# A change to a kernel

A Trainium2 kernel in Tile. Each change is traced through the code before it is run; then its result is given, and at the end why.

## The inputs

From the reference program:

~~~python
D_MODEL = 1024
BATCH = 1
SEQ = 256
DEPTH = 2
HEAD_DIM = 64
A_Q_HEADS = 8
A_KV_HEADS = 2
A_GROUP = A_Q_HEADS // A_KV_HEADS
WINDOW = 128
BLOCK = 128
ROPE_THETA = 500000.0
ROPE_DIM = HEAD_DIM // 4
A_WIDTH = A_Q_HEADS * HEAD_DIM
KV_WIDTH = A_KV_HEADS * HEAD_DIM
B_GROUPS = 8
B_GROUP_DIM = 64
B_WIDTH = B_GROUPS * B_GROUP_DIM
CHUNK = 128
EVEN_IN_WIDTH = A_WIDTH + 2 * KV_WIDTH + 2 * B_WIDTH
EVEN_MIX_WIDTH = A_WIDTH + B_WIDTH
POOL_WINDOWS = (2, 4, 8, 16)
POOL_GROUPS = len(POOL_WINDOWS)
POOL_WIDTH = D_MODEL
POOL_GROUP_DIM = POOL_WIDTH // POOL_GROUPS
MEM_LEN = 256
X_HEADS = 4
X_HEAD_DIM = D_MODEL // X_HEADS
N_EXPERTS = 16
N_EXPERT_GROUPS = 4
EXPERTS_PER_GROUP = N_EXPERTS // N_EXPERT_GROUPS
TOP_K = 2
D_EXPERT = D_MODEL // 2
ALPHA = (2.0 * DEPTH) ** 0.25
BETA = (8.0 * DEPTH) ** -0.25
LN_EPS = 1e-5
GRID_W = 64
CTX_LEN = 256
N_MIXERS = 3
Q_BLOCK = 128
ROPE_BASE = 10000.0
NORM_EPS = 1e-6
DIFF_DH = 64
DIFF_HEADS = D_MODEL // (2 * DIFF_DH)
def setup_inputs(seed=0):
    out = dict(first_inputs(seed))
    for name, value in second_inputs(seed + 1).items():
        if name != "x":
            out[name + "_2"] = value
    return out
def setup_inputs(seed=0):
    import zlib
    import numpy as np
    out = dict(_drawn_inputs(seed))
    spreads = {}
    factors = {'l0_sinks': 8.0,
     'l0_sgu_ln_b': 5.392,
     'ada_b_2': 3.25,
     'norm1_g_2': 8.0,
     'norm2_g_2': 6.848,
     'diff_q_norm_2': 8.0,
     'diff_k_norm_2': 8.0,
     'diff_lambda_q1_2': 64.0,
     'diff_lambda_k1_2': 64.0,
     'diff_lambda_q2_2': 8.0,
     'diff_lambda_k2_2': 8.0,
     'diff_subln_2': 8.0,
     'gqa_q_norm_2': 8.0,
     'gqa_k_norm_2': 8.0}
    for name, (base, spread) in spreads.items():
        noise = np.random.default_rng([zlib.crc32(name.encode()), seed]).standard_normal(out[name].shape)
        drawn = base * np.exp(spread * noise) if base else spread * noise
        out[name] = jnp.asarray(drawn.astype(out[name].dtype))
    for name, factor in factors.items():
        out[name] = (out[name] * factor).astype(out[name].dtype)
    return out
~~~

## The kernel

This version passes the check below. Parts that the changes do not touch are left out, as marked.

~~~python
import math
from contextlib import ExitStack
import numpy as np
import concourse.bass as bass
import concourse.tile as tile
from concourse import mybir
F32 = mybir.dt.float32
F32R = mybir.dt.float32r
I32 = mybir.dt.int32
AF = mybir.ActivationFunctionType
OP = mybir.AluOpType
AX = mybir.AxisListType.X
# ... lines 13 to 17 left out
SLOTS = 64
# ... lines 19 to 26 left out
def _axial(n_tokens, head_dim):
# ... lines 28 to 30 left out
    half = head_dim // 2
# ... lines 32 to 80 left out
        for nh in range(2):
# ... lines 82 to 109 left out
        for s, nm in enumerate("gb"):
# ... lines 111 to 132 left out
        for nm in ("gate", "up"):
# ... lines 134 to 176 left out
def _build(nc, tc, A, out, ctx, order, plan):
    V, S, T, G = nc.vector, nc.scalar, nc.tensor, nc.gpsimd
# ... lines 179 to 181 left out
    def big(shape, dt, nm):
        return bp.tile(shape, dt, tag="big", name=nm, bufs=8)
    def q4(shape, dt, nm):
        return bp.tile(shape, dt, tag="q4", name=nm, bufs=7)
    def s2(shape, dt, nm):
        return bp.tile(shape, dt, tag="s2", name=nm, bufs=8)
    def xt_(nm):
        return bp.tile([128, 1024], F32, tag="x", name=nm, bufs=4)
    def sm(n, nm, dt=F32):
        return sp.tile([128, n], dt, tag="sm" if n <= 8 else "sm2", name=nm, bufs=24 if n <= 8 else 12)
    def mm(shape, nm="mm", tag="A"):
        return pp.tile(shape, F32, tag=tag, name=nm, bufs=3)
    def tp(shape, nm="tp", tag="tp"):
        return pp.tile(shape, F32, tag=tag, name=nm, bufs=2 if tag == "tp" else 3)
# ... lines 196 to 198 left out
    ident = cst[:, C_ID:C_ID + 128]
# ... lines 200 to 202 left out
    def split(hi, lo, src, E=V, H=None):
        (H.tensor_copy if H else S.copy)(hi, src)
        E.tensor_sub(lo, src, hi.bitcast(F32))
# ... lines 206 to 213 left out
    class Stream:
        used, split, loaded, limit, lo, age, whole = 0, 0, 0, 2, (V, V), 0, 2
# ... lines 216 to 275 left out
    W.ready, W.raws, W.held = [], [], []
    def mm3(ps, sh, sl, mh, ml, start, stop_):
        T.matmul(ps, sh, mh, start=start, stop=False)
        T.matmul(ps, sh, ml, start=False, stop=False)
        T.matmul(ps, sl, mh, start=False, stop=stop_)
    def rsqrt(v, n, nm, V=V):
# ... lines 282 to 297 left out
    def tm_half(pss, ts_, xh, xl, halves, k0, nk, width=512):
# ... lines 299 to 306 left out
        pss = [mm([128, 512], f"{name}{t}", tag) for t in range(T_)]
# ... lines 308 to 315 left out
        ps = mm([128, 2, 256], nm)
# ... lines 317 to 362 left out
    def add_ln(idx, x_old, wname, xh, xl, nm, before, between, after, mid=None):
        gb = ln_gb(idx, nm)
        tt = big([128, 2, 1024], F32, nm + "tt")
        st = [sm(16, nm + "st") for _ in range(2)]
        pss, hs = ln_first(tt, st, x_old, wname, xh, xl, mid)
# ... lines 368 to 380 left out
    def ln_acc(tt, st, x_old, t, nh, ps, mid=None):
# ... lines 382 to 386 left out
    def ln_first(tt, st, x_old, wname, xh, xl, mid=None):
        pss = tm_w(wname, (0, 1), xh, xl, mid=mid)
        for t in range(2):
            ln_acc(tt, st, x_old, t, 0, pss[t])
        pss = [mm([128, 512], f"{wname}n{t}", "B") for t in range(2)]
# ... lines 392 to 394 left out
    def add_ln_router(l, x_old, wname, xh, xl, nm):
        gb = ln_gb(3 * l + 1, nm)
        tt = big([128, 2, 1024], F32, nm + "tt")
        st = [sm(16, nm + "st") for _ in range(2)]
        pss, hs = ln_first(tt, st, x_old, wname, xh, xl)
        zh, zl = big([128, 2, 1024], F32R, "zh"), big([128, 2, 1024], F32R, "zl")
# ... lines 401 to 403 left out
        def turn(t, kq):
            p = ps_T[t, kq] = tp([128, 4, 128])
            for i in range(4):
                k = 4 * kq + i
                T.transpose(p[:, i], tt[:, t, k * 128:(k + 1) * 128], ident)
        def turned(t, kq):
            split(th[:, 4 * kq:4 * kq + 4, t * 128:t * 128 + 128], tl[:, 4 * kq:4 * kq + 4, t * 128:t * 128 + 128],
                  ps_T.pop((t, kq)))
        def logits(t):
            for i, s in enumerate((th, tl)):
# ... lines 414 to 416 left out
        def unit(t):
# ... lines 418 to 420 left out
            S.copy(zh[:, t], tt[:, t])
        def rest():
            unit(1)
            for t in range(2):
                G.tensor_sub(zl[:, t], tt[:, t], zh[:, t].bitcast(F32))
            for t in range(2):
                for i, op in enumerate((OP.mult, OP.add)):
                    G.tensor_tensor(tt[:, t], tt[:, t], gb[:, i], op=op)
        ps_T = {}
        S.activation(gb, gb, AF.Copy, scale=ALPHA)
# ... lines 431 to 435 left out
        stats.append(ln_moments(nm, st[0]))
# ... lines 437 to 444 left out
        pl = mm([128, 2, 32], "logit", "B")
# ... lines 446 to 448 left out
        stats.append(ln_moments(nm, st[1]))
# ... lines 450 to 454 left out
        for t, (m, r) in enumerate(stats):
# ... lines 456 to 458 left out
        return tt, zh, zl, lg, rest
# ... lines 460 to 464 left out
    def ada_half(l, j, r, tag):
        w = W.get(f"ada{l}", 2 * j + r, True)
        if r == 0:
            ada_rows.append(mm([128, 512], "ada", tag))
        ps = ada_rows[0]
# ... lines 470 to 475 left out
        row = s2([128, 512], F32, "adar")
        S.copy(row, ps)
        def finish():
            p = mm([128, 4, 128], "adat", tag)
            for b in range(4):
                T.transpose(p[:, b], row[:, b * 128:b * 128 + 128], ident)
# ... lines 482 to 490 left out
        ada_ends.append(finish)
    def ada_gain(l, half):
        a = ada[l][:, 3 * half + 1]
        g = prm[:, (P_N1, P_N2)[half] + 8 * l:(P_N1, P_N2)[half] + 8 * l + 8]
        for c in range(2):
            V.scalar_tensor_tensor(a[:, c], a[:, c], 1.0, g, op0=OP.add, op1=OP.mult)
    def ada_gate(l, half, tag):
        p = mm([128, 128], "gT", tag)
        T.transpose(p[:16], ada[l][:, 3 * half + 2].rearrange("p x k -> p (x k)"), ident)
        gr = s2([128, 128], F32, "gr")
        V.tensor_copy(gr[:16], p[:16])
        G.dma_start(gscr[l][half], gr[:16])
    def gate_row(l, i, c):
        g = q4([128, 1024], F32, "gate") if i == 0 else big([128, 2, 1024], F32, "gate")[:, 0]
# ... lines 505 to 509 left out
    def ada_go(n=1, tag="A"):
# ... lines 511 to 521 left out
    def load_mem(E=V, H=None):
        h, l = big([128, 8, 256], F32R, "memTh"), big([128, 8, 256], F32R, "memTl")
        raw = W.get("memT", 0, True)
        for q in range(4):
            src = raw[q // 2][:, 512 * (q % 2):512 * (q % 2) + 512].rearrange("p (k c) -> p k c", k=2)
            split(h[:, 2 * q:2 * q + 2], l[:, 2 * q:2 * q + 2], src, E, H)
# ... lines 528 to 533 left out
    else:
        W.used = W.split = W.loaded = 1
# ... lines 536 to 539 left out
        for q in range(4):
            c = slice(512 * q, 512 * q + 512)
            nc.sync.dma_start(rx[:, c], A["xT"][:, c])
            nc.sync.dma_start(rwk[:, c], A["w_in0"][0][:, c])
        for q in range(4):
            d, c = (slice(None), slice(2 * q, 2 * q + 2)), slice(512 * (q % 2), 512 * (q % 2) + 512)
            split(xh[d], xl[d], rxv[d])
            hi, lo = wkv[q // 2]
            split(hi[:, c], lo[:, c], rwk[:, 512 * q:512 * q + 512])
    pkv = [mm([128, 256], f"pkv{t}", "B") for t in range(2)]
    tm_half(pkv, (0, 1), fmt(xh), fmt(xl), wkv, 0, 8, 256)
    W.load(2)
    nc.sync.dma_start(posi, A["pos"])
    nc.sync.dma_start(cst, A["cst"])
# ... lines 554 to 567 left out
    V.tensor_tensor(rc, rc, ang, op=OP.max)
# ... lines 569 to 571 left out
    V0 = s2([128, 2, 256], F32, "V0")
    qks = []
    for t in range(2):
        V0v = V0[:, t].rearrange("p (h d e) -> p h d e", h=2, d=2)
        vsrc = pkv[t][:, 128:].rearrange("p (h e) -> p h e", h=2)
        for d in range(2):
            S.copy(V0v[:, :, d], vsrc)
        qk = q4([128, 12, 64], F32, "qk")
        V.tensor_copy(qk[:, 8:10], pkv[t][:, :128].rearrange("p (h e) -> p h e", h=2))
        qks.append(qk)
    pq = tm_w("w_in0", (1, 2), fmt(xh), fmt(xl))
    msk = q4([128, 1024], F32, "msk")[:, :M_N]
    nc.sync.dma_start(msk, A["msk"])
    nc.sync.dma_start(prm, A["prm"])
    nc.sync.dma_start(rows, A["rows"][:, :R_LAM].to_broadcast([128, R_LAM]))
    kds = []
    for t in range(2):
        qk = qks[t]
        S.copy(qk[:, :8].rearrange("p h e -> p (h e)"), pq[t])
        cb = rc[:, 8 * t:8 * t + 8][:, None, :].to_broadcast([128, 10, 8])
        sb = rs[:, 8 * t:8 * t + 8][:, None, :].to_broadcast([128, 10, 8])
        ra, rb = s2([128, 10, 2, 8], F32, "ra"), s2([128, 10, 2, 8], F32, "rb")
# ... lines 594 to 598 left out
        kd = s2([128, 2, 2, 64], F32, "kd")
        for d in range(2):
            V.tensor_copy(kd[:, :, d], qk[:, 8:10])
        kds.append(kd)
    ug = q4([128, 2, 8, 64], F32, "ug")
    pbu = tm_w("w_in0", (3, 4), fmt(xh), fmt(xl))
    wg = q4([128, 8, 128], F32, "wg")
    nc.sync.dma_start(wg, A["sguwT"].rearrange("p (g t) -> p g t", g=8))
    rw = s2([128, 128], F32, "rwraw")
    nc.sync.dma_start(rw, A["router"])
    qkT = big([128, 6, 256], F32, "qkT")
    for t in range(2):
        for half in range(2):
            n = 4 if half == 0 else 2
            p = tp([128, 4, 128])
            for i in range(n):
                src = qks[t][:, 2 * i:2 * i + 2].rearrange("p h e -> p (h e)") if half == 0 else \
                    kds[t][:, i].rearrange("p d e -> p (d e)")
                T.transpose(p[:, i], src, ident)
            S.copy(qkT[:, 4 * half:4 * half + n, t * 128:(t + 1) * 128], p[:, :n])
# ... lines 619 to 622 left out
    for t in range(2):
        W_ = (1 + t) * 128
        Sc = big([128, 8, 256], F32, "Sc")
        for hp in range(4):
            ps = mm([128, 2, 256], "sc", "B")
            h0 = 4 * (hp // 2) + hp % 2
            b = slice((hp % 2) * 64, (hp % 2) * 64 + 64)
# ... lines 630 to 638 left out
        V.tensor_tensor(m, m, sink, op=OP.max)
# ... lines 640 to 644 left out
        Scs.append(Sc)
        dens.append((den, es))
# ... lines 647 to 652 left out
    vt = q4([128, 2, 8, 64], F32, "vt")
    trio = cp.tile([128, 2, 128], F32R, name="trio")
    S.copy(trio, msk[:, M_TRI:M_TRI + 256].rearrange("p (a b) -> p a b", a=2))
    rwhl, rwgb, raff = [], [], []
    for l in range(2):
        hl, gb = cp.tile([128, 8, 32], F32R, name=f"rwhl{l}"), s2([128, 8, 32], F32, "rwgb")
# ... lines 659 to 662 left out
        split(hl[:, :, :16], hl[:, :, 16:], gb[:, :, :16], G, G)
        rwhl.append(hl)
        rwgb.append(gb)
    def router_affine():
        for l in range(2):
            ps = mm([128, 32], "raff", "B")
# ... lines 669 to 673 left out
            raff.append(r)
# ... lines 675 to 683 left out
    def mem_k(l, j, kT):
        ps = fm_chunk(f"xk{l}", j, memh, meml, "memk")
        S.copy(kT[:, 2 * j:2 * j + 2], ps)
    def mem_v(l, nh, vm):
        pss = [mm([128, 512], f"memv{t}") for t in range(2)]
        for i in range(2):
# ... lines 690 to 692 left out
            if i == 1:
                for t in range(2):
                    S.copy(vm[:, t, nh * 512:nh * 512 + 512], pss[t])
# ... lines 696 to 703 left out
    vg = q4([128, 8, 2, 64], F32, "vg")
    units = [(0, 0, 0), (0, 1, 0), (1, 0, 0), (1, 0, 1), (1, 1, 0), (1, 1, 1)]
    PTs, po0 = {}, {}
    def turn0(u):
        t, kh, kc = units[u]
        p = tp([128, 4, 128])
        for i in range(4):
            T.transpose(p[:, i], Scs[t][:, kh * 4 + i, kc * 128:(kc + 1) * 128], ident)
        PTs[u] = s2([128, 4, 128], F32, "PT0")
        S.copy(PTs[u], p)
    def values0(u):
        t, kh, kc = units[u]
        if kc == 0:
            po0[t, kh] = mm([128, 4, 128], "a0", "B")
        po = po0[t, kh]
        T.matmul(po, V0[:, kc, kh * 128:(kh + 1) * 128], PTs[u], start=kc == 0, stop=kc == t)
        if kc == t:
            for o in range(2):
                b = slice(o * 64, o * 64 + 64)
                d = (b, slice(2 * kh, 2 * kh + 2), slice(t * 128, t * 128 + 128))
                split(mh[d], ml[d], po[b, o::2])
    def gate_norm():
# ... lines 726 to 729 left out
        V.tensor_reduce(mu, vf, axis=AX, op=OP.add)
        V.tensor_scalar_mul(mu, mu, 1.0 / 64)
        V.tensor_tensor(vf, vf, bc(mu), op=OP.subtract)
        sq = q4([128, 16, 64], F32, "sq")
        S.activation(sq, vf, AF.Square)
        yield
        V.tensor_reduce(var, sq, axis=AX, op=OP.add)
        V.tensor_scalar(var, var, 1.0 / 64, LN_EPS, op0=OP.mult, op1=OP.add)
        r = rsqrt(var, 16, "sgr")
        V.tensor_tensor(vf, vf, bc(r), op=OP.mult)
        yield
        V.tensor_tensor(vt, vt, gb(0), op=OP.mult)
# ... lines 742 to 749 left out
    sg_gb = q4([128, 2, 512], F32, "sggb")
    nc.sync.dma_start(sg_gb, A["sguln"].to_broadcast([128, 1024]).rearrange("p (a b) -> p a b", a=2))
# ... lines 752 to 758 left out
    for t in range(2):
        nc.sync.dma_start(x[t], A["x"][t])
# ... lines 761 to 769 left out
    pmx = [mm([128, 4, 2, 64], "pmx", "B") for _ in range(2)]
# ... lines 771 to 773 left out
    for t in range(2):
        for q in range(2):
            u = ug[:, t, 4 * q:4 * q + 4]
            tmp = s2([128, 4, 64], F32, "gtmp")
# ... lines 778 to 780 left out
    def gate_T():
        for t in range(2):
            p = tp([128, 4, 128])
            uf = ug[:, t].rearrange("p g c -> p (g c)")
            for i in range(4):
                T.transpose(p[:, i], uf[:, i * 128:(i + 1) * 128], ident)
            d = (slice(None), slice(4, 8), slice(t * 128, t * 128 + 128))
            split(mh[d], ml[d], p)
    V.memset(csil, 0.0)
    S.activation(csil[:, :, :2], prm[:, P_C:P_C + 16].rearrange("p (k c) -> p k c", c=2), AF.Silu)
    def cross(l, x, xh, xl, kT, vm, mid):
        qT = big([128, 8, 256], F32, "xqT")
        for j in range(4):
            ps = fm_chunk(f"xq{l}", j, xh, xl, "xq")
            S.copy(qT[:, 2 * j:2 * j + 2], ps)
# ... lines 796 to 799 left out
        for t in range(2):
            ts_ = slice(t * 128, t * 128 + 128)
            mx, sums = sm(4, "xmx"), sm(4, "xsum")
            for hp in range(2):
                ps = mm([128, 2, 256], "xs", "B")
# ... lines 805 to 810 left out
                P = Ps[t, hp] = s2([128, 2, 256], F32, "xP")
# ... lines 812 to 820 left out
        for t in range(2):
            ts_ = slice(t * 128, t * 128 + 128)
            for hp in range(2):
                p = tp([128, 2, 2, 128])
                for mc in range(2):
                    for i in range(2):
                        T.transpose(p[:, mc, i], Ps[t, hp][:, i, mc * 128:mc * 128 + 128], ident)
                for mc in range(2):
                    (S.copy if mc else V.tensor_copy)(PT[:, mc, 2 * hp:2 * hp + 2, ts_], p[:, mc])
        W.ahead()
        oh, ol = big([128, 8, 256], F32R, "xoh"), big([128, 8, 256], F32R, "xol")
        for h in range(4):
            ps = mm([128, 2, 256], "xo", "B")
# ... lines 834 to 837 left out
            split(oh[:, 2 * h:2 * h + 2], ol[:, 2 * h:2 * h + 2], ps)
        return add_ln_router(l, x, f"xo{l}", fmt(oh), fmt(ol), f"ln2_{l}")
    def exp_exact(e, d, n):
        kf, r, p, sc = (sm(n, "ex" + c) for c in "krps")
        V.tensor_scalar(kf, d, 1.44269504088896341, 12582912.0, op0=OP.mult, op1=OP.add)
# ... lines 843 to 848 left out
        V.tensor_scalar(sc.bitcast(I32), kf, 127.0, 8388608.0, op0=OP.add, op1=OP.mult)
        V.scalar_tensor_tensor(e, p, 1.0, sc, op0=OP.add, op1=OP.mult)
    def gather(l, k, ps, zh, zl, P, dst):
        ks = slice(k * 128, k * 128 + 128)
        for i, z in enumerate((zh, zl)):
            for t in range(2):
                T.matmul(ps, z[:, t, ks], P[:, t], start=i + t == 0, stop=i + t == 2)
        c = P_LN + 16 * (3 * l + 1) + k
        S.activation(dst, ps, AF.Identity, scale=prm[:, c:c + 1], bias=prm[:, c + 8:c + 9])
    def route(l, x):
        tt, zh, zl, lg, rest = x
# ... lines 860 to 866 left out
        V.tensor_reduce(mx, r3(lg), axis=AX, op=OP.max)
# ... lines 868 to 872 left out
        V.tensor_reduce(den, r3(e), axis=AX, op=OP.add)
        V.reciprocal(den, den)
        V.tensor_tensor(r3(sc), r3(e), b16(den), op=OP.mult)
        V.tensor_tensor(r3(bi), r3(sc), rows[:, None, R_BIAS:R_BIAS + 16].to_broadcast([128, 2, 16]), op=OP.add)
        ada_go(2)
        gt, eq = s2([128, 8, 4, 4], F32, "rgt"), s2([128, 8, 4, 4], F32, "req")
# ... lines 879 to 881 left out
        V.tensor_tensor(gt, b_o, b_s, op=OP.is_gt)
        V.tensor_tensor(eq, b_o, b_s, op=OP.is_equal)
        V.tensor_tensor(eq, eq, tri4, op=OP.mult)
        V.tensor_tensor(gt, gt, eq, op=OP.add)
        rank, sel, bs, gs = sm(32, "rank"), sm(32, "sel"), sm(32, "bs"), sm(8, "gs")
        V.tensor_reduce(g4(rank), gt, axis=AX, op=OP.add)
        V.tensor_scalar(sel, rank, 2.0, None, op0=OP.is_lt)
        V.tensor_tensor(bs, bi, sel, op=OP.mult)
        V.tensor_reduce(gs, g4(bs), axis=AX, op=OP.add)
        gm, ge, gsel = sm(2, "gm"), sm(8, "ge"), sm(8, "gsel", F32R)
        gs2, ge2, gsel2 = (a.rearrange("p (t g) -> p t g", t=2) for a in (gs, ge, gsel))
        b4 = lambda a: a[:, :, None].to_broadcast([128, 2, 4])
        V.tensor_reduce(gm, gs2, axis=AX, op=OP.max)
        for t in range(2):
            V.scalar_tensor_tensor(ge2[:, t], gs2[:, t], gm[:, t:t + 1], cst[:, C_DESC:C_DESC + 4],
                                   op0=OP.is_equal, op1=OP.mult)
        V.tensor_reduce(gm, ge2, axis=AX, op=OP.max)
        V.tensor_tensor(gsel2, ge2, b4(gm), op=OP.is_equal)
        W.limit = 0
        esel = sm(32, "esel", F32R)
        V.tensor_tensor(g4(esel), g4(sel), gsel.bitcast(F32)[:, :, None].to_broadcast([128, 8, 4]), op=OP.mult)
        pos = mm([128, 32], "pos", "B")
        tri, one = trio[:, 0], trio[:, 1]
        T.matmul(pos[:, :16], tri, esel[:, :16], start=True, stop=True)
        T.matmul(pos[:, 16:], one, esel[:, :16], start=True, stop=False)
        T.matmul(pos[:, 16:], tri, esel[:, 16:], start=False, stop=True)
        tot = mm([128, 16], "tot", "A")
        for t in range(2):
            T.matmul(tot, one, esel[:, 16 * t:16 * t + 16], start=t == 0, stop=t == 1)
        eself = esel.bitcast(F32)
        ofi, ofint = sm(1, "ofi"), cp.tile([128, 1], I32, name=f"ofint{l}")
        V.tensor_reduce(ofi, tot, axis=AX, op=OP.max)
        V.tensor_scalar(ofint, ofi, SLOTS + 0.5, None, op0=OP.is_gt)
        pm = sm(32, "posm")
        V.scalar_tensor_tensor(pm, pos, 1.0, eself, op0=OP.add, op1=OP.mult)
        ada_end()
        Pm = [q4([128, 2, 512], F32R, "Pm") for _ in range(2)]
        for h in range(2):
            for t in range(2):
                e0 = 16 * t + 8 * h
                V.tensor_tensor(Pm[h][:, t].rearrange("p (e s) -> p e s", e=8),
                                iota[:, None, :SLOTS].to_broadcast([128, 8, SLOTS]),
                                pm[:, e0:e0 + 8][:, :, None].to_broadcast([128, 8, SLOTS]), op=OP.is_equal)
        def weights():
            comb, cd = sm(32, "comb"), sm(2, "cd")
            V.tensor_tensor(comb, sc, eself, op=OP.mult)
            V.tensor_reduce(cd, r3(comb), axis=AX, op=OP.add)
# ... lines 929 to 934 stand in the diff
            for k in ks:
                gather(l, k, mm([128, 512], "gat", tags[k % 2]), zh, zl, Pm[h], xg[h][k // 4][:, k % 4])
        W.limit = 2
        W.load(len(order))
        gather_half(0, range(8))
        return xg, gather_half, Pm, comb, tt
    def hidden_T(hm):
        p = tp([128, 4, 128])
        for i in range(4):
            T.transpose(p[:, i], hm[:, i * 128:(i + 1) * 128], ident)
        hT = s2([128, 4, 128], F32, "hT")
        S.copy(hT, p)
        return hT
    def gated(pg, pu, cgc):
        sg, hm = s2([128, 512], F32, "sg"), s2([128, 512], F32, "hm")
        S.activation(sg, pg, AF.Silu)
        V.scalar_tensor_tensor(hm, pu, cgc, sg, op0=OP.mult, op1=OP.mult)
        return hm
    def out_split(po):
        oh, ol = q4([128, 1024], F32R, "oh"), q4([128, 1024], F32R, "ol")
        for nh in range(2):
            c = slice(nh * 512, nh * 512 + 512)
            split(oh[:, c], ol[:, c], po[nh])
        return oh, ol
    def scatter(oh, ol, lhs, tt, t, tags=("tp", "B")):
        for nh in range(2):
            c = slice(nh * 512, nh * 512 + 512)
            ps = tp([128, 512], "sct", tags[nh])
            T.matmul(ps, lhs, oh[:, c], start=True, stop=False)
            T.matmul(ps, lhs, ol[:, c], start=False, stop=True)
            V.tensor_add(tt[:, t, c], tt[:, t, c], ps)
    def overflow(l, ofint, pm, weights, tt, zh, zl):
        if plan:
            return
        v0 = nc.values_load(ofint[:1, 0:1], min_val=0, max_val=1)
        with tc.If(v0 > 0):
            comb = weights()
            both = s2([128, 16, 4], F32, "both")
            for i, s in enumerate((pm, comb)):
                V.tensor_copy(both[:, :, 2 * i:2 * i + 2], s.rearrange("p (t e) -> p e t", t=2))
            G.dma_start(lists[l].rearrange("a p c -> p a c"), both.rearrange("p (a s) c -> p a (s c)", s=2))
            with tc.For_i(0, 8, 1) as pair:
                px = sm(8, "px")
                nc.sync.dma_start(px, lists[l][bass.ds(pair, 1)].rearrange("a p c -> (a p) c"))
                for s in range(2):
                    for r in range(2):
                        beyond(l, pair, s, px[:, 4 * s:4 * s + 4], SLOTS + 128 * r, tt, zh, zl)
    def beyond(l, pair, half, px, first, tt, zh, zl):
        ps_, P2 = sm(2, "ps"), s2([128, 2, 128], F32R, "P2")
# ... lines 984 to 990 stand in the diff
        for t in range(2):
            T.matmul(pc2[:, :1], P2[:, t].bitcast(F32), px[:, 2 + t:3 + t], start=t == 0, stop=t == 1)
        cg2 = sm(1, "cg2")
        V.tensor_copy(cg2, pc2[:, :1])
        p = tp([128, 4, 128])
        for t in range(2):
            T.transpose(p[:, t], P2[:, t].bitcast(F32), ident)
        PT2 = s2([128, 2, 128], F32R, "PT2")
        S.copy(PT2, p[:, :2])
        def chunk(nm, c):
            d = raw2[c % 2]
            nc.sync.dma_start(d, A[f"{nm}{l}"][bass.ds(pair, 1), c, :, 1024 * half:1024 * half + 1024]
                              .rearrange("a p n -> (a p) n"))
            return d
        both = big([128, 2, 1024], F32, "raw2")
        raw2 = both[:, 0], both[:, 1]
        pss = []
        for nm in ("gate", "up"):
            ps = mm([128, 512], "p" + nm[0])
            for c in range(4):
                w = chunk(nm, c)
                for kk in range(2):
                    k = 2 * c + kk
                    T.matmul(ps, x2[:, k], w[:, kk * 512:kk * 512 + 512], start=k == 0, stop=k == 7)
            pss.append(ps)
        hT = hidden_T(gated(*pss, cg2))
        po = [mm([128, 512], f"po{nh}", "B") for nh in range(2)]
        for k in range(4):
            w = chunk("down", k)
            for nh in range(2):
                T.matmul(po[nh], hT[:, k], w[:, nh * 512:nh * 512 + 512], start=k == 0, stop=k == 3)
        oh, ol = out_split(po)
        for t in range(2):
            scatter(oh, ol, PT2[:, t], tt, t)
    def moe(l, x, hooks):
        xg, gather_half, Pm, comb, tt = route(l, x)
        PT = [q4([128, 4, 2, 128], F32R, "PmT") for _ in range(2)]
        hm, hT, o = {}, {}, {}
        def first(p, nm):
            ps = mm([128, 512], "p" + nm[0])
            h, b = divmod(p, 4)
            for c in range(4):
                w = W.get(f"{nm}{l}", (p, c), True)
                for kk in range(2):
                    k = 2 * c + kk
                    for s in range(2):
                        T.matmul(ps[64 * s:64 * s + 64], xg[h][k // 4][:, k % 4, 128 * b + 64 * s:128 * b + 64 * s + 64],
                                 w[s][:, kk * 512:kk * 512 + 512], start=k == 0, stop=k == 7)
                W.load(len(order))
            return ps
        def down(p, hT):
            po = [mm([128, 512], f"po{nh}", "B") for nh in range(2)]
            for k in range(4):
                w = W.get(f"down{l}", (p, k), True)
                for nh in range(2):
                    for s in range(2):
                        T.matmul(po[nh][64 * s:64 * s + 64], hT[:, k, 64 * s:64 * s + 64],
                                 w[s][:, nh * 512:nh * 512 + 512], start=k == 0, stop=k == 3)
                W.load(len(order))
            return out_split(po)
        def back(p, t, *tags):
            scatter(*o[p], PT[p // 4][:, p % 4, t], tt, t, *tags)
        W.spare.update(big=1)
        for p in range(9):
            if p == 4:
                W.spare["big"] = 3
            if p == 8:
                W.spare.update(w=0, big=0, x=1 - l, q=1 - l)
                W.lo = V, G
            if p < 8:
                pg = first(p, "gate")
            if p == 0:
                gather_half(1, range(4), "BB")
                pc = mm([128, 128], "pc", "B")
                for q in range(8):
                    for t in range(2):
                        T.matmul(pc[:, 16 * q:16 * q + 16], Pm[q // 4][:, t, 128 * (q % 4):128 * (q % 4) + 128].bitcast(F32),
                                 comb[:, 16 * t:16 * t + 16], start=t == 0, stop=t == 1)
                cg = cp.tile([128, 8], F32, name=f"cg{l}")
                for s in range(2):
                    V.tensor_copy(cg[64 * s:64 * s + 64], pc[64 * s:64 * s + 64, s:s + 127:18])
            else:
                hT[p - 1] = hidden_T(hm.pop(p - 1))
            if p > 1:
                back(p - 2, 0)
            if p < 8:
                pu = first(p, "up")
                hm[p] = gated(pg, pu, cg[:, p:p + 1])
            if p == 0:
                gather_half(1, range(4, 8), "BB")
                for h in range(2):
                    for t in range(2):
                        ps = tp([128, 4, 128])
                        for i in range(4):
                            T.transpose(ps[:, i], Pm[h][:, t, i * 128:i * 128 + 128].bitcast(F32), ident)
                        S.copy(PT[h][:, :, t], ps)
# ... lines 1087 to 1090 left out
            if p:
                o[p - 1] = down(p - 1, hT.pop(p - 1))
# ... lines 1093 to 1110 left out
    last, tt = moe(0, x, {8: lambda: next(mk)})
# ... lines 1112 to 1128 left out
    G.dma_start(band.rearrange("p a b c -> p (a b c)"), A["band"].bitcast(F32R))
    invc = q4([128, 4, 256], F32, "invc")
    G.dma_start(invc, A["invc"].rearrange("p (g t) -> p g t", g=4))
    hh, hl = big([128, 2, 1024], F32R, "h1h"), big([128, 2, 1024], F32R, "h1l")
    for nh in range(2):
        pss = tm_w("w_in1", (2 * nh, 2 * nh + 1), fmt(xh), fmt(xl), tag="AB"[nh])
        for t in range(2):
            c = slice(nh * 512, nh * 512 + 512)
            split(hh[:, t, c], hl[:, t, c], pss[t])
# ... lines 1138 to 1141 left out
    def pool_out(g):
        split(ph[:, 2 * g:2 * g + 2], pl_[:, 2 * g:2 * g + 2], pfs[g])
    for g in range(4):
        ps = mm([128, 2, 256], "pool", "AB"[g % 2])
        for i in range(2):
            c = slice((2 * g + i) * 128, (2 * g + i) * 128 + 128)
# ... lines 1148 to 1152 left out
        pf = s2([128, 2, 256], F32, "pf")
        V.tensor_tensor(pf, ps, invc[:, g][:, None, :].to_broadcast([128, 2, 256]), op=OP.mult)
        pfs.append(pf)
# ... lines 1156 to 1163 left out
        ps = mm([128, 2, 256], "mapd")
# ... lines 1165 to 1187 left out
    def lhs_of(hT):
        return tuple((lambda k, t, h=h: h[k // 4][:, k % 4, t * 128:(t + 1) * 128]) for h in hT)
    def square_sum(ss, t, hf=None):
        junk = s2([128, 512], F32, "junk")
        for h in ((0, 1) if hf is None else (hf,)):
            S.activation(junk, xs4[t][:, 512 * h:512 * h + 512], AF.Square, accum_out=ss[:, t, h:h + 1])
    def rms_r(ss, xc, nm, E=V):
# ... lines 1195 to 1198 left out
    def rms_z(ss, xc, nm, E=V):
        r = rms_r(ss, xc, nm, E)
        z = []
        for t in range(2):
            zt = q4([128, 1024], F32, nm + "z")
            E.tensor_scalar_mul(zt, xs4[2 * xc + t], r[:, t:t + 1])
            z.append(zt)
# ... lines 1206 to 1209 left out
    def rms_steps(l, half, xc, hT, z):
        sA, sB = 3 * half + 1, 3 * half
        for kp in range(4):
            p = tp([128, 2, 2, 128])
            for i in range(2):
                for t in range(2):
                    c = (2 * kp + i) * 128
                    T.transpose(p[:, i, t], z[t][:, c:c + 128], ident)
            f = s2([128, 2, 256], F32, "hf")
# ... lines 1219 to 1222 left out
            d = (slice(None), slice(2 * kp % 4, 2 * kp % 4 + 2), slice(256 * xc, 256 * xc + 256))
            V.tensor_copy(hT[0][kp // 2][d], f)
            V.tensor_sub(hT[1][kp // 2][d], f, hT[0][kp // 2][d].bitcast(F32))
            yield
    def rms_tile(l, half, hT, ss, t):
        v, z = sm(1, "rtv"), q4([128, 1024], F32, "rtz")
# ... lines 1229 to 1232 left out
        a = ada[l][:, 3 * half:3 * half + 2, 0]
        for kp in range(4):
            p, f = tp([128, 2, 128]), s2([128, 2, 128], F32, "hf")
            for i in range(2):
                c = (2 * kp + i) * 128
                T.transpose(p[:, i], z[:, c:c + 128], ident)
# ... lines 1239 to 1241 left out
            d = (slice(None), slice(2 * kp % 4, 2 * kp % 4 + 2), slice(t * 128, t * 128 + 128))
            V.tensor_copy(hT[0][kp // 2][d], f)
            V.tensor_sub(hT[1][kp // 2][d], f, hT[0][kp // 2][d].bitcast(F32))
        yield
    def rope_tables(name, dh, off, E=V):
        n = dh // 4
        raw = s2([128, 2, 2, dh], F32, "rtraw")
        G.dma_start(raw.rearrange("p a b c -> p (a b c)"), A[name])
        gains = s2([128, 2, dh], F32, "gains")
        G.dma_start(gains.rearrange("p a b -> p (a b)"), A["rows"][:, off:off + 2 * dh].to_broadcast([128, 2 * dh]))
        yield
        tabs = []
        both = q4([128, 2, 2, 2, 128], F32, "tb") if dh == 128 else None
        for i in range(2):
            tb = bp.tile([128, 2, 2, dh], F32, tag="tb", name="tb", bufs=2) if dh == 64 else both[:, i]
# ... lines 1257 to 1263 left out
            tabs.append(tb)
        yield tabs
    def rotate(qs, nt, nh, t0, dh, tb, E=V):
        n = dh // 4
        sq = s2([128, 512], F32, "rot")[:, :nt * nh * dh].rearrange("p (t h d) -> p t h d", t=nt, h=nh)
# ... lines 1269 to 1276 left out
    def residual(ps, t, nh, gate, ss=None, E=V):
        c = slice(512 * nh, 512 * nh + 512)
        tmp = s2([128, 512], F32, "rtmp")
        V.tensor_tensor(tmp, ps, gate[t // 2][:, c], op=OP.mult)
# ... lines 1281 to 1286 left out
    def lambda_():
        lt, ls = s2([128, 2, 64], F32, "lt"), sm(2, "ls")
        lr = s2([128, 4, 64], F32, "lr4")
        G.dma_start(lr, A["rows"][:, R_LAM:R_LAM + 256].to_broadcast([128, 256]).rearrange("p (a b) -> p a b", b=64))
        V.tensor_tensor(lt, lr[:, 0:2], lr[:, 2:4], op=OP.mult)
        V.tensor_reduce(ls, lt, axis=AX, op=OP.add)
# ... lines 1293 to 1296 left out
    class Quarter:
        def __init__(self, qd):
            self.qd, self.w, self.ps, self.todo = qd, {}, {}, []
            self.T = [[q4([128, 2, 512], F32R, f"d{a}T")] for a in "qk"]
            if qd == 2:
                lo = [wp.tile([128, 1024], F32R, tag=t, name=t, bufs=6) for t in ("wh", "wl")]
            else:
                both = big([128, 2, 1024], F32R, "dlo")
                lo = both[:, 0], both[:, 1]
            for i in range(2):
                self.T[i].append(lo[i].rearrange("p (h t) -> p h t", h=2))
            self.v = q4([128, 4, 256], F32, "dv")
            self.rq, self.ss = sm(16, "drq"), {}
        def half(self, part, xc, t, last):
# ... lines 1311 to 1315 left out
            for i, (hi, lo) in enumerate(self.w[part]):
                for kk in range(4):
                    k, c = 4 * i + kk, slice(kk * 256, kk * 256 + 256)
# ... lines 1319 to 1326 left out
        def end(self, part, xc, ps):
            if part == 2:
                S.copy(self.v[:, 2 * xc:2 * xc + 2], ps)
                return
            qs, sq = s2([128, 2, 4, 64], F32, "qs"), s2([128, 512], F32, "qsq")
            S.copy(qs.rearrange("p t h d -> p t (h d)"), ps)
# ... lines 1333 to 1341 left out
            self.todo.append([0, part, xc, qs, r if part else None])
# ... lines 1343 to 1348 left out
        def turn(self, age=0):
            self.scale(2 * age)
            while self.todo and self.todo[0][0] >= age * (1 + self.todo[0][1]):
                _, part, xc, qs, _ = self.todo.pop(0)
                p = tp([128, 2, 2, 128])
                qf = qs.rearrange("p t (h m) d -> p t h (m d)", h=2)
                for h in range(2):
                    for t in range(2):
                        T.transpose(p[:, h, t], qf[:, t, h], ident)
# ... lines 1358 to 1363 left out
                else:
                    split(hi, lo, p)
    class Unit:
        po, rs, os = {}, {}, []
# ... lines 1368 to 1370 left out
        def scores(self):
# ... lines 1372 to 1375 left out
            pss = [mm([128, 512], "dsc", "B")[:, :n] for _ in range(2)]
            for m, ps in enumerate(pss):
                b = slice(64 * m, 64 * m + 64)
# ... lines 1379 to 1384 left out
            for m in range(2):
                P = s2([128, 512], F32, "dP")
                S.activation(P[:, :n], pss[m], AF.Exp, bias=mx[:, m:m + 1], scale=rq[:, m:m + 1],
                             accum_out=self.sums[:, m:m + 1])
                self.P.append(P)
# ... lines 1390 to 1398 left out
        def turn(self):
            p = tp([128, 4, 128])
            for kc in range(self.nk):
                T.transpose(p[:, kc], self.P[0][:, kc * 128:(kc + 1) * 128], ident)
            S.copy(self.P[1][:, :self.nk * 128], p[:, :self.nk].rearrange("p a b -> p (a b)"))
        def values(self):
            key = self.Q.qd, self.h
            if key not in self.po:
                self.po[key] = mm([128, 4, 128], "po2")
            po = self.po[key]
            for kc in range(self.nk):
                T.matmul(po[:, self.ti], self.P[1][:, kc * 128:(kc + 1) * 128],
                         self.Q.v[:, self.k0 + kc, self.h * 128:self.h * 128 + 128],
                         start=kc == 0, stop=kc == self.nk - 1)
            if self.ti == 1:
                g = self.finish(self.po.pop(key), self.rs.pop(key))
                next(g)
                self.os.append(g)
        def finish(self, po, rs):
            b4 = lambda a: a[:, :, None].to_broadcast([128, 4, 128])
            os_, sq, ss = q4([128, 4, 128], F32, "os"), s2([128, 4, 128], F32, "osq"), sm(4, "oss")
            V.tensor_tensor(os_, po, b4(rs), op=OP.mult)
# ... lines 1421 to 1428 left out
            p = tp([128, 4, 128])
            for t in range(4):
                T.transpose(p[:, t], os_[:, t], ident)
# ... lines 1432 to 1441 left out
    def swiglu(l, xcs, hT, fills, end, hooks={}):
        nt = 2 * len(xcs)
        n = 128 * nt
        tiles = order4[-nt:]
# ... lines 1446 to 1451 left out
        def products(ps, hi, lo, cs):
            for k in range(8):
                c = slice(k * 128, k * 128 + 128)
                h_, l_ = (h[k // 4][:, k % 4, cs] for h in hT)
# ... lines 1456 to 1458 left out
        def chunk(j, first=None):
            w = W.get(f"gu{l}", j)
            pss = [mm([128, 512], "fg"), mm([128, 512], "fu")]
            if first is None:
                for ps, (hi, lo) in zip(pss, w):
                    products(ps, hi, lo, slice(0, n))
            else:
                for ps, (hi, lo) in zip(pss, w):
                    products(ps, hi, lo, slice(256, 512))
                first()
                for ps, (hi, lo) in zip(pss, w):
                    products(ps, hi, lo, slice(0, 256))
            W.ahead()
            sg = s2([128, 512], F32, "fsg")
            S.activation(sg[:, :n], pss[0][:, :n], AF.Silu)
            V.tensor_tensor(sg[:, :n], pss[1][:, :n], sg[:, :n], op=OP.mult)
            hd = hid[j] = q4([128, 2, 512], F32R, "hid")
            split(hd[:, 0, :n], hd[:, 1, :n], sg[:, :n])
        def down_half(ps, t, j, half, i0, i1):
            hi, lo = half
            ts_ = slice(t * 128, t * 128 + 128)
            for i in range(2):
                c = slice(i * 512, i * 512 + 512)
                mm3(ps, hid[j + i][:, 0, ts_], hid[j + i][:, 1, ts_], hi[:, c], lo[:, c],
                    i == 0 and i0, i == 1 and i1)
        chunk(0, fills)
        ada_step()
        chunk(1)
        ada_end()
        gate = {xc: gate_row(l, 1, xc) for xc in xcs}
        k0 = 0
        for b, nk in enumerate(FFN_BLOCKS):
            for j in range(k0 + 1 + (b == 0), k0 + nk + (b < 3)):
                chunk(j)
                if l == 0 and j in (5, 11, 17):
                    ada_go(2, "B")
            if b < 3:
                for nh in range(2):
                    pss = {t: mm([128, 512], "fd", "B" if i < 3 else "A") for i, t in enumerate(tiles)}
# ... lines 1498 to 1502 left out
                    for t in tiles:
                        residual(pss[t], t, nh, gate)
# ... lines 1505 to 1510 left out
        for n, (t, nh) in enumerate(last):
# ... lines 1512 to 1515 left out
            for i, h in enumerate(hs[nh]):
                down_half(ps, t, k0 + 2 * i, h, i == 0, i == nk // 2 - 1)
            end(ps, t, nh, gate)
    hT = Lh = Ll = None
    Qs, oTs = [], {}
    def context_rows():
        W.spare["x"] = 1
        lambda_()
        for t in range(2):
            xs4[2 + t] = xt_(f"c{t}")
            G.dma_start(xs4[2 + t], A["ctx"][t])
    def context_start():
        nonlocal hT, Lh, Ll, tabs
# ... lines 1529 to 1538 left out
        hT = hT_tiles("h0")
        Lh, Ll = lhs_of(hT)
        rms_T(0, 0, 1, hT, z)
        Qs.append(Quarter(0))
        W.lo = G, G
        gb5.append(ln_gb(5, "ln3_1"))
# ... lines 1545 to 1547 left out
    last, tt = moe(1, x, {1: context_rows, **{p: lambda: next(cs) for p in (4, 5, 6, 8)}})
    W.whole = 4
    mv, zx = sm(4, "ln3_1mv"), []
    for t in range(2):
        last(t, (("tp", "tp"), ("A", "A"))[t])
# ... lines 1553 to 1576 left out
        S.activation(zx[t], xs4[t], AF.Square, accum_out=ss[:, t:t + 1])
# ... lines 1578 to 1638 left out
        ps = mm([128, 512], "dout")
# ... lines 1640 to 1653 left out
    gate = [gate_row(0, 0, c) for c in range(2)]
# ... lines 1655 to 1665 left out
    hT = None
    pss = {}
    for i, t in enumerate(order4):
        for nh, (hi, lo) in enumerate(hs):
# ... lines 1670 to 1677 left out
    hT = hT_tiles("f0")
# ... lines 1679 to 1702 left out
    def context_T():
# ... lines 1704 to 1708 left out
        hT = hT2
# ... lines 1710 to 1736 left out
        ps = mm([128, 512], "gkv", "B")
# ... lines 1738 to 1770 left out
    gate = [gate_row(1, 0, 0)]
# ... lines 1772 to 1811 left out
    def g_scores(u):
        kv, t, hq = u // 8, u // 4 % 2, u % 4
        ps = mm([128, 512], "gsc", "B")
# ... lines 1815 to 1817 left out
        V.tensor_reduce(m, ps, axis=AX, op=OP.max)
        V.scalar_tensor_tensor(m, m, -1.0, r, op0=OP.mult, op1=OP.mult)
        P = s2([128, 512], F32, "gP")
        S.activation(P, ps, AF.Exp, bias=m, scale=r, accum_out=s)
# ... lines 1822 to 1826 left out
    def g_turn(u):
# ... lines 1828 to 1830 left out
        P, _ = Pg.pop(u)
# ... lines 1832 to 1835 left out
    def g_values(b):
        kv, t = divmod(b, 2)
        po = mm([128, 4, 128], "gpo")
# ... lines 1839 to 1867 left out
    pss = [mm([128, 512], "gout") for _ in range(2)]
# ... lines 1869 to 1876 left out
    hT = hT_tiles("f1")
    rT = [rms_tile(1, 1, hT, ss, t) for t in range(2)]
    for t in range(2):
        ps = mm([128, 512], "gout", "B")
# ... lines 1881 to 1893 left out
def kernel(**inputs):
# ... lines 1895 to 1898 left out
    A = {n: nc.dram_tensor(n, a.shape, mybir.dt.from_np(a.dtype), kind="ExternalInput").ap()
# ... lines 1900 to 1905 left out
~~~

## The check

Each version is built for the chip and then run in the instruction-level simulator with its race detector on. The run must end, and the outputs must be finite and agree with the reference within bounds. A version can fail by a data race, a semaphore race, a deadlock, NaN or inf, wrong values, a read of memory that it has not written, or a refusal by the build. The simulator fills memory that was never written with NaN and refuses most reads of bytes that still belong to an earlier tile. Tile gives a tile its slot at its first write; tiles of one tag take their slots in the order in which the code first writes them, while other ready work may be reordered; a deadlock over slots is found when the kernel is built.

## Change 1, to the kernel above

~~~diff
--- before.py
+++ after.py
@@ -929,6 +929,7 @@
             V.reciprocal(cd, cd)
             V.tensor_tensor(r3(comb), r3(comb), b16(cd), op=OP.mult)
             return comb
+        overflow(l, ofint, pm, weights, tt, zh, zl)
         comb = weights()
         xg = [[big([128, 4, 512], F32, "xg") for _ in range(2)] for _ in range(2)]
         def gather_half(h, ks, tags="AB"):
@@ -984,7 +985,7 @@
         V.tensor_scalar_add(ps_, px[:, :2], -float(first))
         for t in range(2):
             V.tensor_scalar(P2[:, t], iota, ps_[:, t:t + 1], None, op0=OP.is_equal)
-        x2 = q4([128, 8, 128], F32, "x2")
+        x2 = big([128, 2, 8, 128], F32, "x2")[:, 0]
         for k in range(8):
             gather(l, k, mm([128, 512], "gat", "B")[:, :128], zh, zl, P2, x2[:, k])
         pc2 = mm([128, 4], "pc2", "B")
~~~

### Trace

1. The diff, in order.
   - Hunk 1 adds `overflow(l, ofint, pm, weights, tt, zh, zl)` in `route`, between the definition of `weights` and `comb = weights()`. It reaches `values_load`, a `tc.If`, a `tc.For_i`, tags sm, sm2, s2, q4, big, PSUM tags A, B, tp, and DRAM `lists[l]`.
   - Hunk 2 moves `x2` from q4 `[128, 8, 128]` to index 0 of a big tile `[128, 2, 8, 128]`.

2. Names. `ofint`, `pm`, `weights`, `tt`, `zh`, `zl` are all bound earlier in `route`. No other printed line calls `overflow`, and `moe` does not receive `ofint` or `pm`, so the block looks newly live. With `plan` true it returns at once. It calls no `W.get`, so the recorded order of weight pieces is unchanged.

3. Is the flag written before it is read? `V.tensor_scalar(ofint, ofi, SLOTS + 0.5, None, op0=OP.is_gt)` writes the int32 tile from the maximum of `tot`. A count of 64 gives 0 and 65 gives 1. Both values lie inside `min_val=0, max_val=1`. Tile carries the dependency to the load.

4. Is the branch taken? The 64 columns of `Pm` hold each expert's first 64 tokens. A 65th token would be lost without `overflow`, and the kernel above agrees with the reference. A count above 64 is therefore unlikely, though a small loss inside the bounds cannot be excluded. The block must still build.

5. If it is taken, is `tt` in its final form? `rest()` multiplies and shifts `tt` on GpSimd and writes `zl`. The call is not printed, but `gather_half(0, range(8))` reads `zl` in the same function, and no `rest()` stands between `W.limit = 0` and that gather. It therefore lies before the new call, and `scatter` adds onto a finished `tt`.

6. Shape of `x2`: 2·8·128·4 = 8192 bytes, equal to `[128, 2, 1024]` F32, so the big slot does not grow. `[:, 0]` is `[128, 8, 128]`. `x2[:, 0]` through `x2[:, 7]` are each written by `gather`'s activation before `T.matmul(ps, x2[:, k], w[...])`. The unused second half is never read.

7. Can big run out inside the block? `tt`, `zh`, `zl` are held, and `x2` and `raw2` make 5 of 8. Directly afterwards `gather_half(0, range(8))` first writes 2 of the 4 `xg` tiles, giving 5 in code that already works, so at least two slots must come free without help from later work. For `(s, r)` = (0,0), (0,1), (1,0), (1,1) each pair is released after its matmuls. `W.limit = 0` is set earlier; the stream body is left out.

8. q4 has 7 slots. `Pm` holds 2, `oh` and `ol` take 2, and `PT` is first written later in `moe`. That is 4 plus any earlier survivor. Moving `x2` removes a claim here. s2 holds `P2`, `PT2`, `sg`, `hm`, `hT`, with `both` only until its DMA: 6 of 8.

9. sm2 has 12 slots. `sc`, `esel`, `pm` stay, and the inner `comb` is one more before the outer one. `px`, `ps_`, `cg2`, `cd` are small users of 24.

10. PSUM: A, B, tp give 3+3+2 = 8 banks. In `beyond`, "gat" tiles pass one at a time through B, and `pc2` is read into `cg2`. Gate and up use two A banks, and `po` uses two B banks. `out_split` reads both before `scatter` needs B for `nh` = 1. `ada_end()` precedes the call, and `pos` and `tot` have been read. No cycle appears.

11. Operands. `gather` pairs F32R `zh`/`zl` with F32R `P2` into `[128, 128]`; start falls at i+t = 0 and stop at i+t = 2. The expert matmuls pair F32 with F32 over 512 columns, one bank, as the Trainium skill's PSUM page requires. GpSimd issues only a DMA from SBUF, so it touches no PSUM. The widths of `iota` and `lists` are left out.

12. Do the list indices agree? `both` holds per expert pm for two token tiles and then comb for two. Merging two experts gives 8 columns. `px[:, 4*s:4*s+4]` with columns 0:2 and `2 + t` picks the right ones for s = 0 and 1. `first` is 64, then 192, covering positions up to 320, beyond 256 tokens.

13. `lists[l]` goes out on the GpSimd queue and comes back on sync. The Trainium skill's DMA page says that only the completion semaphore orders such a pair. Its declaration is unseen, and the access runs only when the branch is taken.

14. Weighing: the riskiest new access is `x2` in big with `tt`, `zh`, `zl` held, closed by 5 slots against the 5 needed right after. Remaining risk is a slot held by an unseen line across the block, or an unseen shape. The forecast is that the version builds, most likely skips the branch, and agrees with the reference.

Verdict before the run: it passes the check (chance of passing: 76 in 100).

### Result

The version deadlocked.

~~~text
DeadlockException: Deadlock detected!
Tile oh_2327 (needed by I-2186, BassTileConditionalBlock from kernel.py::971) is waiting for a slot of tag 'q4' of pool 'big' (bufs=7); only 4 of that tag's slots are held (by Pm_2166, Pm_2167, spare_2118, spare_2119), but this control-flow block can't start until as many are free as its body uses.
If the tiles on a line above must be live at the same time, raise bufs= for their tag or give some of them another tag.
  line 1903, in kernel: with tile.TileContext(nc) as tc:
~~~

## Trying a fix

The message says that `oh_2327` waits for tag q4 (bufs=7), of which `Pm_2166`, `Pm_2167`, `spare_2118` and `spare_2119` hold 4. Three are free, and the conditional block starts only when its whole need is free. The added call in `route` puts the block while both `Pm` tiles await `gather`; the two spares are likely stream pieces read later. Waiting cannot free them. Step 8 counted one `oh`, `ol` pair and no spares, but `overflow` calls `beyond` four times per loop pass, and `out_split` makes a new pair each time: 8 tiles, of which more than three are reserved. A repair can bound the reservation. One pair per loop pass, reused by the four calls, needs 2. `x2` and `raw2` have the same repeated allocation in big beside `tt`, `zh`, `zl`, so they are shared too.

~~~diff
--- before.py
+++ after.py
@@ -952,6 +952,6 @@
         V.scalar_tensor_tensor(hm, pu, cgc, sg, op0=OP.mult, op1=OP.mult)
         return hm
-    def out_split(po):
-        oh, ol = q4([128, 1024], F32R, "oh"), q4([128, 1024], F32R, "ol")
+    def out_split(po, outs=None):
+        oh, ol = outs or (q4([128, 1024], F32R, "oh"), q4([128, 1024], F32R, "ol"))
         for nh in range(2):
             c = slice(nh * 512, nh * 512 + 512)
@@ -977,14 +977,16 @@
             with tc.For_i(0, 8, 1) as pair:
                 px = sm(8, "px")
+                x2 = big([128, 2, 8, 128], F32, "x2")[:, 0]
+                raw = big([128, 2, 1024], F32, "raw2")
+                outs = q4([128, 1024], F32R, "oh"), q4([128, 1024], F32R, "ol")
                 nc.sync.dma_start(px, lists[l][bass.ds(pair, 1)].rearrange("a p c -> (a p) c"))
                 for s in range(2):
                     for r in range(2):
-                        beyond(l, pair, s, px[:, 4 * s:4 * s + 4], SLOTS + 128 * r, tt, zh, zl)
-    def beyond(l, pair, half, px, first, tt, zh, zl):
+                        beyond(l, pair, s, px[:, 4 * s:4 * s + 4], SLOTS + 128 * r, tt, zh, zl, x2, raw, outs)
+    def beyond(l, pair, half, px, first, tt, zh, zl, x2, both, outs):
         ps_, P2 = sm(2, "ps"), s2([128, 2, 128], F32R, "P2")
         V.tensor_scalar_add(ps_, px[:, :2], -float(first))
         for t in range(2):
             V.tensor_scalar(P2[:, t], iota, ps_[:, t:t + 1], None, op0=OP.is_equal)
-        x2 = big([128, 2, 8, 128], F32, "x2")[:, 0]
         for k in range(8):
             gather(l, k, mm([128, 512], "gat", "B")[:, :128], zh, zl, P2, x2[:, k])
@@ -1004,5 +1006,4 @@
                               .rearrange("a p n -> (a p) n"))
             return d
-        both = big([128, 2, 1024], F32, "raw2")
         raw2 = both[:, 0], both[:, 1]
         pss = []
@@ -1021,5 +1022,5 @@
             for nh in range(2):
                 T.matmul(po[nh], hT[:, k], w[:, nh * 512:nh * 512 + 512], start=k == 0, stop=k == 3)
-        oh, ol = out_split(po)
+        oh, ol = out_split(po, outs)
         for t in range(2):
             scatter(oh, ol, PT2[:, t], tt, t)
~~~

The block now names two q4 tiles against three free slots, and two big tiles in place of eight, so the reported wait should close. Each reuse overwrites its tile only after the readers of the previous call, an order that Tile adds. The remaining risk is a deadlock over another tag that the first one hid: s2 still has five tiles per call in 8 slots, and tiles held by left-out lines are unseen. Chance of passing: 66 in 100.

The patched version passed the check.

The run confirms that the q4 wait is gone; the patched version was not run on a chip. The patch cures the fault for the check and keeps the new call and `x2` in big. It gives up overlap between the four `beyond` calls, which now share `x2`, `raw` and `outs`. The hunk that shares the big tiles was not tested alone. Whether the run took the branch is not shown, so the pass shows that the block builds, not that its loop computes the right values. That the spares are stream pieces was a guess at left-out lines. `P2` and `PT2` could be shared likewise.

## Why change 1 failed

The rule that decides is in the message: a control-flow block starts only when "as many are free as its body uses". The four calls of `beyond` belong to one body, so their q4 need is reserved before the first instruction of `tc.If`. `gather_half` and, in `moe`, the `pc` matmuls and the transposes into `PT` read the `Pm` tiles only after it. Before the change no printed line called `overflow`, so no such body was built.

On a chip. The build stops while the instructions are being ordered, so no program exists and nothing reaches a chip.

The trace in hindsight. Step 8 went wrong: "`oh` and `ol` take 2 ... That is 4 plus any earlier survivor." It counted one call, as if slots had to be free only when each instruction needs them. The body's need must be free at its start. The two spares were also missed.

Step 7 made the same assumption for big: "each pair is released after its matmuls". `x2` and `raw2` over four calls were eight tiles, with at most five slots free beside `tt`, `zh` and `zl`. Whether that was a second shortage is not shown: the message does not name it, and the patched version makes only two.

Step 8's "6 of 8" for s2 also counts one call rather than the body. That did no harm: the patched version still creates 21 s2 tiles in 8 slots and passes, so the need is not the bare total of tiles. A peak in program order does not fit the first run either: one `oh`, `ol` pair is two tiles, and three q4 slots were free. A total capped at `bufs` fits both runs, though they do not prove it. Step 4's question whether the branch is taken has no bearing on a build failure. Step 14 rested the pass on step 7's count.

To carry over. When a change makes a `tc.If` or `tc.For_i` body live, count for each tag the tiles that its body uses over all its unrolled Python calls, capped at `bufs`, and compare that bound with the slots left by other tiles still read after the block. Peak liveness of one call is not enough. Where the bound does not fit, create the tiles once and share them among the calls, or, as the message says, raise `bufs=` or give some tiles another tag.
